# A change to a kernel

A Trainium2 kernel in raw Bass. Each change is traced through the code before it is run; then its result is given, and at the end why.

## The inputs

From the reference program:

~~~python
D_MODEL = 2048
BATCH = 1
SEQ = 512
DEPTH = 1
DEC_BATCH = 1
DEC_SEQ = 64
PAST_LEN = 256
CHUNK = 64
N_META = 16
EPS = 1e-6
MLSTM_H = 8
MLSTM_DH = 128
MLSTM_W = MLSTM_H * MLSTM_DH
HGRN_H = 4
HGRN_DK = 128
HGRN_DV = 128
HGRN_W = HGRN_H * HGRN_DV
RWKV_H = 8
RWKV_DH = 64
RWKV_W = RWKV_H * RWKV_DH
RWKV_RANK_W = 64
RWKV_RANK_A = 64
RWKV_GN_EPS = 64e-5
N_BRANCH = 3
A_SIZES = (MLSTM_W, MLSTM_W, MLSTM_W, MLSTM_H, MLSTM_H, MLSTM_W, MLSTM_W)
B_SIZES = (HGRN_H * HGRN_DK, HGRN_H * HGRN_DK, HGRN_W, HGRN_W)
C_SIZES = (RWKV_W, RWKV_W, RWKV_W, RWKV_RANK_W, RWKV_RANK_A, RWKV_W)
G_SIZES = (D_MODEL,) * N_BRANCH
A_COLS = sum(A_SIZES)
B_COLS = sum(B_SIZES)
C_COLS = sum(C_SIZES)
G_COLS = sum(G_SIZES)
N_IN = A_COLS + B_COLS + C_COLS + G_COLS
kernel_name = 'hybrid_mlstm_hgrn2_rwkv7_stream_step'
~~~

The reference program's inputs, by name, type and shape:

~~~text
x_prompt: float32 [1, 512, 2048]
x_sample: float32 [1, 64, 2048]
state_mlstm_C: float32 [1, 1, 8, 128, 128]
state_mlstm_n: float32 [1, 1, 8, 128]
state_mlstm_m: float32 [1, 1, 8]
state_hgrn_S: float32 [1, 1, 4, 128, 128]
state_rwkv_S: float32 [1, 1, 8, 64, 64]
cache_rwkv_shift: float32 [1, 1, 1, 2176]
meta_tokens: float32 [16, 2048]
norm_pre: float32 [1, 2048]
norm_post: float32 [1, 2048]
w_in: float32 [1, 2048, 15504]
mlstm_b_i: float32 [1, 8]
mlstm_b_f: float32 [1, 8]
mlstm_norm: float32 [1, 1024]
hgrn_lb_logits: float32 [1, 512]
hgrn_norm: float32 [1, 512]
rwkv_mu: float32 [1, 2176]
rwkv_w0: float32 [1, 512]
rwkv_w_up: float32 [1, 64, 512]
rwkv_a0: float32 [1, 512]
rwkv_a_up: float32 [1, 64, 512]
rwkv_k_k: float32 [1, 512]
rwkv_k_a: float32 [1, 512]
rwkv_r_k: float32 [1, 512]
rwkv_gn_g: float32 [1, 512]
rwkv_gn_b: float32 [1, 512]
w_proj_a: float32 [1, 1024, 2048]
w_proj_b: float32 [1, 512, 2048]
w_proj_c: float32 [1, 512, 2048]
w_out: float32 [1, 2048, 2048]
~~~

## The kernel

This version passes the check below. Parts that the changes do not touch are left out, as marked.

~~~python
from contextlib import ExitStack
import numpy as np
import concourse.bass as bass
from concourse import mybir
F32 = mybir.dt.float32
F32R = mybir.dt.float32r
ALU = mybir.AluOpType
ACT = mybir.ActivationFunctionType
AX = mybir.AxisListType
P = 128
D = 2048
KT = D // P
NS, NM, NP = 64, 16, 512
T = NS + NM + NP
HALF = T // 2
# ... lines 16 to 21 left out
C0 = NS + NM
NCH = 5
START = [0] + [C0 + P * c for c in range(4)]
# ... lines 25 to 28 left out
NH_A, NH_B, NP_C = 8, 4, 4
# ... lines 30 to 42 left out
N_G = NH_A * A_GATES + C_LEFT + B_LEFT
PLAIN = 6
N_PAIRS = (N_G - PLAIN) // 2 + NH_A
# ... lines 46 to 91 left out
    last = [n for n in range(PRODUCTS * p + m) if row_slot(n // PRODUCTS, n % PRODUCTS) == row_slot(p, m)]
# ... lines 93 to 104 left out
def constants():
    s, t = np.arange(P)[:, None], np.arange(P)[None]
    apart = (s < NS) == (t < NS)
    live = apart & (s < C0) & (t < C0)
    full = {"ident": np.eye(P), "blocks": s // 64 == t // 64}
    masks = {
# ... lines 111 to 115 left out
        "carry": np.tile(~np.isin(np.arange(T), [0, NS] + START[1:]), (P, 1)),
    }
    at = {}
# ... lines 119 to 153 left out
class Steps:
    def __init__(self, sem, names):
        self.sem, self.names, self.next = sem, names.split(), 0
        assert len(set(self.names)) == len(self.names)
    def after(self, i, step):
        return self.sem, i * len(self.names) + (self.names.index(step) + 1)
    def done(self, instruction, step):
        assert self.names[self.next % len(self.names)] == step, step
        self.next += 1
        return instruction.then_inc(self.sem, 1)
STEPS = {
# ... lines 165 to 173 left out
    "mlstm_vector": """
        scalars n0 v_rows v_weighted decay_args probs state1 state2 state3 state4 states inside
# ... lines 176 to 178 left out
    "mlstm_tensor": """
        k_turned v_turned scores updates inside carried h_turned states_turned""",
    "mlstm_pool": """
        masked h_mean h_rstd""",
    "rwkv_vector": """
# ... lines 184 to 190 stand in the diff
        t1 t2 t3 t4 z_exp t5 tk out0 out1 out2 out3 out4
        y_squares y_log y_rstd state_out""",
    "rwkv_tensor": """
        ranks kk_lengths kk_turned bE_turned kE_turned bu_ uk_ yb_ yk_ turned0 au1 du1 v_turned turned1 au2 du2 turned2 au3
        du3 turned3 au4 du4 turned4 au5 du5 uk_v bonus_sums turned5 au6 du6 solved u_carried0 y_part0 state_part0 u_carried1 state_part1 y_part1
        u_carried2 state_part2 y_part2 u_carried3 state_part3 y_part3 u_carried4 state_part4 y_part4
        y_sums states_turned y_square_sums""",
    "rwkv_pool": """
        unit_blocks square_zeros""",
    "hgrn_vector": """
        logit logit0 soft_inv softmax bound rest f1 f2 f3 f k log_copy log_sums end_args args0 scaled0 args1
        ends khat meta_from_zero masked7 scaled1 args2 masked0 scaled2 args3 masked1 scaled3 args4 masked2
        scaled4 args5 masked3 scaled5 args6 masked4 scaled6 masked5 masked6 state1 state2 state3 state4
        states z1 z2 gate o_unit y""",
# ... lines 205 to 222 left out
    "row_adds": """
        c11 u2 u5 u3 c22 c21 c12""",
# ... lines 225 to 271 left out
def build(nc, x_all, w_stream, full_in, masks_in, vecs_in, low_in, c0_in, hgrn_s0, rwkv_s0, norm_post,
          y_prompt, y_sample, c_p, n_p, m_p, hs_p, rs_p, sh_p, c_s, n_s, m_s, hs_s, rs_s, sh_s):
    ctx = ExitStack()
    with ctx:
        def sb(name, cols, dt=F32, rows=P):
            return ctx.enter_context(nc.sbuf_tensor(name, [rows, cols], dt))
        def sem(name):
            return ctx.enter_context(nc.semaphore(name))
        def steps(name):
            return Steps(sem(name), STEPS[name])
# ... lines 282 to 300 left out
        eends, bend = sb("rwkv_end_decays", 8), sb("hgrn_end_decays", 8)
# ... lines 302 to 311 left out
        bra, brb = br
        ident = full[:, CONST_AT["ident"][0]:CONST_AT["ident"][1]]
# ... lines 314 to 334 left out
        def halves(bank, n=HALF):
            return bank[:, :].rearrange("p (b n) -> p b n", b=2)[:, :, 0:n]
        def split2(v):
            return v.rearrange("p (b n) -> p b n", b=2)
        def prompt_part(bank):
            return bank[:, :].rearrange("p (b n) -> p b n", b=2)[:, :, 64:320]
        def shift_in(act, f, n, dst, tile_done, evac_done):
            act.wait_ge(tile_done, n + 1)
            src = acc[SLOT_OF(n)]
            f(dst[:, 1:NS + 1], src[:, 0:NS], ACT.Copy)
            f(dst[:, NS + 2:C0 + 2], src[:, 832:848], ACT.Copy)
            return f(split2(dst[:, C0 + 2:T + 2]), prompt_part(src), ACT.Copy).then_inc(evac_done, 1)
        w_here = [sem(f"weights_loaded{k}") for k in range(2)]
        hi_done, lo_done = sem("weights_hi_done"), sem("weights_lo_done")
        tile_done, evac_done = sem("tile_product_done"), sem("tile_evacuated")
        consts_here, masks_here, vecs_here = sem("constants_loaded"), sem("masks_loaded"), sem("vectors_loaded")
        gates_out = [sem(f"gate_rows_stored{b}") for b in range(2)]
        y_out = sem("branch_rows_stored")
        x_here = [sem(f"x_rows_loaded{t}") for t in range(5)]
        x_sums, x_means, x_rstd = sem("x_sums_done"), sem("x_means_done"), sem("x_rstd_done")
        x_scaled = sem("x_rows_scaled")
        early_hi, early_lo = sem("first_blocks_hi_done"), sem("first_blocks_lo_done")
        second_hi = sem("second_tile_pieces_hi_done")
        x_turned, x_hi, x_lo = sem("x_turned"), sem("x_hi_done"), sem("x_lo_done")
        cv = Carver()
# ... lines 360 to 362 left out
        def given(t, rows):
            pieces = []
            for a, b, at in ((0, NS, 0), (NS, KEPT, C0), (KEPT, T, NS)):
# ... lines 366 to 372 left out
        cv = Carver()
        GI, XF, AB, LF, BC, MR, MT = (cv(T) for _ in range(7))
# ... lines 375 to 382 left out
        cv = Carver(10 * T)
        aq, ak, av = (cv(T) for _ in range(3))
# ... lines 385 to 404 left out
        at = 6 * KH * TH
        cv = Carver(at)
        S1, S2 = cv(D // 2), cv(D // 2)
        u5_row, u3_row = cv(TH), cv(TH)
        cv = Carver(n_scr - 4 * 2 * TH)
        assert cv.at >= mlstm_end
        corner_tmp = [cv(2 * TH, 2, TH) for _ in range(4)]
        cv = Carver(at + D)
# ... lines 413 to 415 left out
        cv = Carver()
        saved = [cv(KH * TH, KH, TH) for _ in range(2)]
        p1_row, u2_row = ybuf[:, 0:TH], ybuf[:, TH:KEPT]
        row_banks = [b[:, o:o + TH] for b in (acc[0], acc[1], bra) for o in (0, 512)]
        KLO, KHI, TLO, THI = slice(0, KH), slice(KH, KT), slice(0, TH), slice(TH, KEPT)
        def corner(k, t):
            return xh[:, k, t], xl[:, k, t]
        cv = Carver()
        cz, cvv, bon, rh = (cv(T) for _ in range(4))
# ... lines 425 to 429 left out
        x1_sums = cv.at
        ca, LL, kk, cb, ctmp = (cv(T) for _ in range(5))
        x2 = cv.at
        kkh, bh, kh, bE, kE = (cv(T) for _ in range(5))
# ... lines 434 to 441 stand in the diff
        TKT = cv(640, 5, 128)
        assert cv.at <= x1_rows
        cv = Carver(x1_rows)
        UU = cv(640, 10, 64)
# ... lines 446 to 448 left out
        cv = Carver(x1_sums)
# ... lines 450 to 454 left out
        cv = Carver(x2)
# ... lines 456 to 461 left out
        SLOTS = [(brb, P * k) for k in range(8)] + [(bra, 768), (bra, 896)]
        cv = Carver(x2)
        yc, ysq, yv = cv(T), cv(T), cv(T)
        pv = pk[:, 0:PAIR_VECS + 4]
        cv = Carver()
        bz, bez, EE = (cv(T) for _ in range(3))
        on = cv(5 * 128, 5, 128)
        BST = cv(7 * 128, 7, 128)
        to_the_end = cv.at
        bef, bep, bq, bk, bv, AL, khat, qhat = (cv(T) for _ in range(8))
# ... lines 472 to 479 left out
        cv = Carver(n_scr - KT * KEPT)
# ... lines 481 to 485 left out
        cv = Carver()
        gin = cv(6 * KEPT, 2, 3, KEPT)
        gs = cv(3 * KEPT, 3, KEPT)
        mz = [cv(KEPT) for _ in range(3)]
        assert cv.at <= n_scr - KT * KEPT
        cv = Carver()
# ... lines 492 to 501 left out
        def wanted_rows(a, b):
            cuts = [(lo, hi, to) for lo, hi, to in ((a, min(b, NS), y_sample), (max(a, NS), b, y_prompt)) if lo < hi]
            return [(lo - a, hi - a, to[lo:hi, :] if to is y_sample else to[lo - NS:hi - NS, :]) for lo, hi, to in cuts]
        squares = pk_all[:, 4:8, :].rearrange("p a b -> p (a b)")[:, 0:5 * KT].rearrange("p (t n) -> p t n", t=5)
        ranks_in = sem("rank_weights_loaded")
        state_in, rwkv_in, hgrn_in, states_out = sem("mlstm_state_loaded"), sem("rwkv_state_loaded"), sem("hgrn_state_loaded"), sem("states_stored")
        y_here = [sem(f"branch_rows_loaded{k}") for k in range(3)]
        g_here = [sem(f"gate_rows_loaded{k}") for k in range(2)]
        shift_out = sem("shift_rows_stored")
# ... lines 511 to 516 stand in the diff
        USED_AT = [sum(m not in (7, 11, KT - 1) for m in range(k + 1)) for k in range(KT)]
        USED_PER_PAIR = USED_AT[KT - 1]
        out_sums = [sem(f"y_sums_done{p}") for p in range(2)]
        out_means = [sem(f"y_means_done{p}") for p in range(2)]
        out_rstd = [sem(f"y_rstd_done{p}") for p in range(2)]
        rows_done, stored = sem("y_rows_done"), sem("y_rows_stored")
        res_here = [sem(f"residual_loaded{k}") for k in range(5)]
# ... lines 524 to 528 left out
        R_ = {k: steps(f"row_{k}") for k in ("hi", "lo", "sums", "products", "copies", "adds", "sigmoids", "gates")}
        T_ = {k: steps(f"corner_{k}") for k in ("sums", "hi", "early_lo", "late_lo")}
        T1_ = {k: steps(f"first_corner_{k}") for k in ("sums", "hi", "lo")}
        q_here = [sem(f"weight_quarters_loaded{q}") for q in range(4)]
        corner_saved, corner_free, corner_back = sem("corner_saved"), sem("corner_free"), [sem(f"corner_loaded{m}") for m in range(2)]
        h_here, y_gated = sem("unit_rows_loaded"), sem("gated_rows_stored")
        corner_hi, corner_lo = sem("corner_hi_back"), sem("corner_lo_back")
        E_ = {k: steps(k) for k in ("shift_vector", "shift_tensor", "shift_scalar")}
        P_ = {k: steps(k) for k in ("merge_vector", "merge_scalar", "merge_tensor")}
        OUT_ = [{k: steps(f"{name}_{k}") for k in ("vector", "scalar", "tensor")} for name in ("out", "again")]
# ... lines 539 to 542 left out
        def _(sp):
# ... lines 544 to 622 left out
            def gated_out(i):
                sp.wait_ge(*R_["gates"].after(i, "y"))
                sp.dma_start(yspill[i], gbuf[1][:, 0:KEPT]).then_inc(y_gated, 16)
            for p in range(N_PAIRS):
# ... lines 627 to 643 left out
                if i is None:
                    if p and out_gates(p - 1) is not None:
                        gated_out(out_gates(p - 1))
                    sp.wait_ge(*R_["adds"].after(p, "c21"))
                    sp.dma_start(graw[gate_row(pair_gates(p)[1])], gbuf[1][:, 0:KEPT]).then_inc(gates_out[1], 16)
                    sp.wait_ge(*R_["adds"].after(p, "c12"))
                    sp.dma_start(graw[gate_row(pair_gates(p)[0])], gbuf[0][:, 0:KEPT]).then_inc(gates_out[0], 16)
                else:
                    sp.wait_ge(*R_["gates"].after(i, "silu"))
                    sp.dma_start(side_row, yspill[i]).then_inc(h_here, 16)
            next_load(C_N)
            for i in range(NP_C):
                for j in range(C_RUN):
# ... lines 657 to 661 left out
                    if j == 1:
                        if i:
                            sp.wait_ge(*C_["rwkv_tensor"].after(i - 1, "bonus_sums"))
                        for h in range(2):
                            sp.dma_start(r_in[0:64, 64 * h:64 * h + 64], rwkv_s0[2 * i + h]).then_inc(rwkv_in, 16)
# ... lines 667 to 717 left out
            with looped(sp, 0, KT // 2 - 1) as i:
                for j in range(2):
                    next_load(Num(PROJ_N, 2, i, j + 1), ahead=LATE)
                    jj = sp.snap(i * 2 + (j + 2))
                    sp.wait_ge(*P_["merge_scalar"].after(i, f"gates{j}"))
# ... lines 723 to 735 left out
            def rows_out(t, h):
                a, b = ROW_TILES[t][3:5]
                for lo, hi, to in wanted_rows(a, b):
                    sp.dma_start(to[:, half_cols(h)], YT[lo:hi, t, half_cols(h)]).then_inc(stored, 16)
# ... lines 740 to 771 left out
        def _(pe):
            mm = nc.tensor.matmul
            turn = nc.tensor.transpose
# ... lines 775 to 907 left out
            def turn_h(i):
                pe.wait_ge(*vt.after(i, "h_unit"))
                for c in (1, 2, 3, 4, 0):
                    o = psum_col(c)
                    n = P if c else NS
                    last = turn(brb[:, o:o + n], hn[0:n, c, :], ident[0:n, 0:n])
                pt.done(last, "h_turned")
                for m in range(2):
                    last = turn(bra[:, P * m:P * m + P], AST[:, 5 + m, 0:P], ident)
                pt.done(last, "states_turned")
# ... lines 918 to 933 left out
            def turn_n():
                pe.wait_ge(*vt.after(NH_A - 1, "y"))
                pe.wait_ge(*at.after(NH_A - 1, "state_out"))
                A2["norm_rows_tensor"].done(turn(bra[0:16, 0:P], nout[:, :, :].rearrange("p a b -> p (a b)"), ident), "n_turned")
# ... lines 938 to 944 left out
            def row_product(p, name, operand, x):
                m = STEPS["row_products"].split().index(name)
                slot, bank = row_slot(p, m), row_banks[row_bank(p, m)]
                pe.wait_ge(*R_["lo"].after(p, operand))
                for k in range(KH):
                    w = slice(P * k, P * k + P)
                    for a, b in ((q_hi, x[0]), (q_hi, x[1]), (q_lo, x[0])):
                        last = mm(bank, a[slot][:, w], b[:, k, :], start=(k == 0 and a is q_hi and b is x[0]), stop=(k == KH - 1 and a is q_lo))
                R_["products"].done(last, name)
            added = R_["adds"].after
            pe.wait_ge(evac_done, G_AT + PLAIN - 1)
            for p in range(N_PAIRS):
# ... lines 957 to 959 left out
                if p:
                    pe.wait_ge(*added(p - 1, "u2"))
# ... lines 962 to 973 left out
                if p:
                    pe.wait_ge(*added(p - 1, "u3"))
# ... lines 976 to 978 left out
                if p:
                    pe.wait_ge(*added(p - 1, "c12"))
# ... lines 981 to 983 left out
            pe.wait_ge(*added(N_PAIRS - 1, "c21"))
            pt, vt, at, gt = (C_[k] for k in ("rwkv_tensor", "rwkv_vector", "rwkv_scalar", "rwkv_pool"))
            for i in range(NP_C):
                def N(j, i=i):
                    return C_N + C_RUN * i + j
                def ranks():
# ... lines 990 to 994 left out
                    pe.wait_ge(*R_["adds"].after(N_PAIRS - 1, "c12"))
                    for h in range(2):
                        for m, bank in enumerate(br):
                            r = slice(64 * m, 64 * m + 64)
                            last = mm(bank[:, 512 * h:512 * h + HALF], low_w[r, :], low[r, HALF * h:HALF * h + HALF], start=True, stop=True)
# ... lines 1000 to 1003 left out
                        last = mm(bra[:, 512 * h:512 * h + HALF], blocks, ctmp[:, HALF * h:HALF * h + HALF], start=True, stop=True)
                    pt.done(last, "kk_lengths")
                def bonus():
                    pe.wait_ge(rwkv_in, 32 * i + 32)
# ... lines 1008 to 1014 stand in the diff
                def span(c):
                    return slice(START[c], START[c] + P)
                def turn_to_rows(src, bank, step, ready):
                    pe.wait_ge(*vt.after(i, ready))
                    for c in range(NCH):
                        last = turn(bank[:, P * c:P * c + P], src[:, span(c)], ident)
                    pt.done(last, step)
                def pairs(lhs, rhs, step, free):
                    pe.wait_ge(*vt.after(i, "rh" if step == "yb_" else "kh"))
                    for f in free:
                        pe.wait_ge(*f)
                    for c in range(NCH):
                        for r, bank in zip(halves64, br):
                            last = mm(bank[:, P * c:P * c + P], lhs[r, span(c)], rhs[r, span(c)], start=True, stop=True)
                    pt.done(last, step)
                UNITS = [(2 * j + m, m) for j in range(5) for m in range(2)] + [(2 * j + m, 1 - m) for j in range(5) for m in range(2)]
                QUARTERS = [(2 * j + m, m ^ across) for j in range(5) for across in range(2) for m in range(2)]
                def place(q, m, crossed):
                    half, n = (q % 2, 5 * m + q // 2) if crossed else (m, q)
                    return halves64[half], n
                def a_d(lv, crossed):
                    for q, m in QUARTERS if crossed else UNITS:
                        r, (to, n) = halves64[m], place(q, m, crossed)
                        first = DD1[r, q, :].rearrange("p (b two w) -> p b two w", two=2, w=1 << lv)[:, :, 0, :]
                        last = mm(bra[to, JOIN_AT + 32 * n:JOIN_AT + 32 * n + 32], AT[r, q, r], first, start=True, stop=True)
                    pt.done(last, f"au{lv}")
                def d_a_d(lv, crossed):
                    for q, m in QUARTERS if crossed else UNITS:
                        r, (at_, n) = halves64[m], place(q, m, crossed)
# ... lines 1044 to 1047 left out
                def level_a_d(lv):
                    if lv == 1:
                        pe.wait_ge(*at.after(i, "t0"))
                    elif lv == LEVELS - 1:
                        pe.wait_ge(*vt.after(i, "state0"))
# ... lines 1053 to 1074 left out
                def turn_pairs(lv):
                    for j in range(5):
                        last = turn(brb[:, P * j:P * j + P], DD1[:, 2 * j:2 * j + 2, :].rearrange("p q n -> p (q n)"), ident)
                    pt.done(last, f"turned{lv}")
                def turn_squares(src, lv):
                    for k, (bank, o) in enumerate(SLOTS):
                        w = (k - 1) % 10
                        last = turn(bank[:, o:o + P], src[:, w:w + 2, :].rearrange("p q n -> p (q n)"), ident)
# ... lines 1083 to 1086 left out
                def w1():
                    pe.wait_ge(*vt.after(i, "inv5"))
                    for q in range(10):
                        c, h = q % 5, q // 5
                        for r in halves64:
                            last = mm(bra[r, 64 * q:64 * q + 64], KTm[:, q, r], vT[:, c, 64 * h:64 * h + 64], start=True, stop=True)
                    pt.done(last, "uk_v")
                def solved():
                    pe.wait_ge(*vt.after(i, "inv6"))
                    for q in range(10):
                        for r in halves64:
                            mm(bra[r, 64 * q:64 * q + 64], DDT[:, q, r], W1[:, q, :], start=True, stop=True)
                    for c in range(NCH):
                        for h, r in enumerate(halves64):
                            last = mm(brb[r, P * c:P * c + P], kkT[:, c, r], DDT[:, 5 * h + c, :], start=True, stop=True)
                    pt.done(last, "solved")
                def from_state(c):
                    pe.wait_ge(*vt.after(i, "tv" if c == 0 else f"state{c}"))
# ... lines 1105 to 1124 stand in the diff
                        pt.done(last, f"state_part{c}")
                    def output():
                        L, n = LEN[c], (NS if c == 0 else P)
                        for h, r in enumerate(heads):
                            mm(brb[r, 640 * h:640 * h + L], vT[0:L, c, r], KM[0:L, 5 * h + c, 0:L], start=True, stop=False)
# ... lines 1130 to 1136 stand in the diff
                        output()
                        end_state()
                    else:
                        end_state()
                        pe.wait_ge(*at.after(i, f"out{c - 1}"))
                        output()
                def means():
                    pe.wait_ge(*vt.after(i, "state5"))
# ... lines 1145 to 1147 left out
                    pt.done(last, "y_sums")
                def variances():
                    pe.wait_ge(*at.after(i, "y_squares"))
                    for h in range(2):
                        last = mm(brb[:, 512 * h:512 * h + HALF], blocks, ysq[:, HALF * h:HALF * h + HALF], start=True, stop=True)
# ... lines 1153 to 1159 stand in the diff
                    pe.wait_ge(*at.after(i, ready))
                    turn_to_rows(src, bank, step, when)
                plan = [
                    (2, lambda: turn_to_rows(kkh, bra, "kk_turned", "kkh")),
                    (4, lambda: turn_to_rows(bE, brb, "bE_turned", "bE")),
                    (5, lambda: turned_again("kk_rows", kE, bra, "kE_turned", "kE")),
                ]
                free = (at.after(i, "bE_rows"), at.after(i, "kE_rows"))
                for block, name, lhs, rhs in ((7, "bu", bh, kkh), (10, "uk", kh, kkh), (13, "yb", bh, rh), (16, "yk", kh, rh)):
                    plan.append((block, lambda name=name, lhs=lhs, rhs=rhs, free=free: pairs(lhs, rhs, f"{name}_", free)))
# ... lines 1170 to 1176 left out
                plan += [(39, w1), (39, bonus), (46, solved)]
                block = 48
                for c in range(NCH):
# ... lines 1180 to 1184 left out
            for i in range(NH_B):
                def N(j, i=i):
                    return B_N + B_RUN * i + j
                def turn_rows(src, bank, step):
                    for c in range(NCH):
                        last = turn(bank[0:LEN[c], P * c:P * c + P], src[:, START[c]:START[c] + LEN[c]], ident)
                    pt.done(last, step)
                sides = [slice(0, 64), slice(64, 128)]
                def half_pairs(k, q, o):
                    for c in range(NCH):
                        for h, r in enumerate(sides):
                            tok = slice(START[c] + 64 * h, START[c] + 64 * h + 64)
                            last = mm(brb[r, o + 64 * c:o + 64 * c + 64], k[:, tok], q[:, tok], start=True, stop=True)
                    return last
                def level_pairs(lv):
# ... lines 1200 to 1204 left out
                    else:
                        for c in range(1, NCH):
                            last = mm(brb[0:64, 64 * c:64 * c + 64], qk[:, START[c]:START[c] + 64], qk[:, START[c] + 64:START[c] + P], start=True, stop=True)
# ... lines 1208 to 1213 left out
                def updates():
                    pe.wait_ge(*at.after(i, "v_rows"))
                    mm(bra[:, 0:P], khtok[0:NS, 0, :], vbtok[0:NS, 0, :], start=True, stop=True)
                    for c in range(1, NCH):
                        last = mm(bra[:, P * c + P:P * c + 2 * P], khtok[:, c, :], vbtok[:, c, :], start=True, stop=True)
                    last = mm(bra[:, P:2 * P], khtok[NS:C0, 0, :], vbtok[NS:C0, 0, :], start=True, stop=True)
                    pt.done(last, "updates")
                def outputs():
                    pe.wait_ge(*vt.after(i, "states"))
                    pe.wait_ge(hgrn_in, 16 * i + 16)
                    for c in range(NCH):
                        n, o = LEN[c], slice(P * c, P * c + P)
                        mm(brb[0:n, o], qhat[:, START[c]:START[c] + n], BST[:, c, :], start=True, stop=False)
                        last = mm(brb[0:n, o], PS[0:n, c, 0:n], vbtok[0:n, c, :], start=False, stop=True)
                    pt.done(last, "outputs")
                def turn_o():
                    pe.wait_ge(*vt.after(i, "o_unit"))
                    for c in (1, 2, 3, 4, 0):
                        o = psum_col(c)
                        n = P if c else NS
                        last = turn(bra[:, o:o + n], on[0:n, c, :], ident[0:n, 0:n])
# ... lines 1235 to 1250 left out
            E_["shift_tensor"].done(turn(brb[0:64, 0:P], shpad[:, :], ident), "shift_turned")
# ... lines 1252 to 1318 left out
        def _(act):
# ... lines 1320 to 1329 left out
            def plain(n, dst):
                f(split2(dst[:, 0:KEPT]), source(n), ACT.Copy).then_inc(evac_done, 1)
# ... lines 1332 to 1336 left out
            def in_order(n, dst, scale=1.0, meta=True):
                act.wait_ge(tile_done, n + 1)
                placed(dst, acc[SLOT_OF(n)], ACT.Copy, meta=meta, scale=scale).then_inc(evac_done, 1)
# ... lines 1340 to 1365 left out
            placed(XF[0:8, :], acc[0], ACT.Copy, rows=slice(32, 40)).then_inc(evac_done, 1)
# ... lines 1367 to 1390 left out
            def state_out(i, stores=None):
                act.wait_ge(*G.after(i, "states_turned"))
# ... lines 1393 to 1438 left out
            def row_hi(p, name):
# ... lines 1440 to 1449 left out
                if free:
                    act.wait_ge(R_["products"].sem, free)
# ... lines 1452 to 1454 left out
            def first_row(p):
                act.wait_ge(*R_["products"].after(p, "p1"))
                if p:
                    act.wait_ge(*R_["adds"].after(p - 1, "u2"))
# ... lines 1459 to 1477 left out
            def sigmoid_z(i):
                act.wait_ge(*R_["adds"].after(2 * i + 1, "c21"))
                if i:
                    act.wait_ge(*R_["gates"].after(i - 1, "y"))
                R_["sigmoids"].done(f(side_row, gbuf[1][:, 0:KEPT], ACT.Sigmoid), "z")
            def sigmoid_o(i):
                act.wait_ge(*R_["adds"].after(2 * i + 1, "c12"))
                R_["sigmoids"].done(f(gbuf[0][:, 0:KEPT], gbuf[0][:, 0:KEPT], ACT.Sigmoid), "o")
            for p in range(N_PAIRS):
                top = p == N_PAIRS - 1
# ... lines 1488 to 1498 left out
                if top:
                    row_hi(p, "s3")
                    act.wait_ge(R_["products"].sem, PRODUCTS * p + 4)
# ... lines 1502 to 1518 left out
            with looped(act, 0, NP_C) as i:
# ... lines 1520 to 1526 left out
                f(split2(LL), halves(bra), ACT.Exp, scale=-1.0, bias=pv[:, 16:17])
                S.done(f(split2(ca), halves(brb), ACT.Exp, scale=-1.0, bias=pv[:, 17:18]), "rank_exps")
# ... lines 1529 to 1531 left out
                f(rh, LL, ACT.Exp)
# ... lines 1533 to 1539 left out
                S.done(f(ctmp, ctmp, ACT.Ln, scale=float(2 ** 20)), "kk_log")
                act.wait_ge(*S.after(i, "kk_log"))
                S.done(f(ctmp, ctmp, ACT.Exp, scale=-0.5, bias=tenln2[:, 0:1]), "kk_rsqrt")
                shift_in(act, f, N(1), PB[1], tile_done, evac_done)
                def rows_of(dst, bank, after, step):
# ... lines 1545 to 1552 stand in the diff
                shift_in(act, f, N(2), PB[0], tile_done, evac_done)
                split_hi(N(4))
                def squares_out(dst, lv):
                    for m, to, k in ((1, 0, 0), (1, 8, 8), (0, 0, 1), (0, 7, 8), (0, 9, 0)):
                        bank, o = SLOTS[k]
                        n = 2 if k == 8 else 8 if m else 7 if k else 1
                        r = slice(64 * m, 64 * m + 64)
                        src = bank[r, o:o + P * n].rearrange("p (q two s) -> p q two s", q=n, two=2)[:, :, m, :]
                        last = f(dst(r, slice(to, to + n)), src, ACT.Copy)
# ... lines 1562 to 1567 left out
                rows_of(vT, brb, "v_turned", "v_rows")
# ... lines 1569 to 1583 left out
                S.done(f(TKT[:, :, :].rearrange("p a b -> p (a b)"), brb[:, 0:5 * P], ACT.Copy), "tk")
                for c in range(NCH):
                    act.wait_ge(*G.after(i, f"y_part{c}"))
                    for h in range(2):
                        r = slice(64 * h, 64 * h + 64)
                        last = f(ysb[r, START[c]:START[c] + LEN[c]], brb[r, 640 * h:640 * h + LEN[c]], ACT.Copy)
# ... lines 1590 to 1597 left out
                S.done(f(split2(yv), halves(brb), ACT.Ln, scale=1.0 / 64, bias=gn_eps[:, 0:1]), "y_log")
                act.wait_ge(*S.after(i, "y_log"))
                S.done(f(yv, yv, ACT.Exp, scale=-0.5), "y_rstd")
                act.wait_ge(*G.after(i, "states_turned"))
# ... lines 1602 to 1614 left out
            def head(i, last_head=False):
# ... lines 1616 to 1635 left out
                def rows_of(dst, after, step):
                    act.wait_ge(*G.after(i, after))
                    f(dst[0:C0, 0, :], bra[0:C0, 0:P], ACT.Copy)
                    S.done(f(dst[:, 1:5, :].rearrange("p a b -> p (a b)"), bra[:, P:5 * P], ACT.Copy), step)
# ... lines 1640 to 1642 left out
                rows_of(khtok, "k_turned", "k_rows")
# ... lines 1644 to 1676 left out
            def gates(i, j):
# ... lines 1678 to 1729 left out
        def _(dve):
# ... lines 1731 to 1821 left out
            def head(N, i, stores=None):
                def own(step):
                    dve.wait_ge(*V.after(i, step))
# ... lines 1825 to 1850 left out
                V.done(v.tensor_copy(AST[:, 1, :], bra[:, 129:258]), "state1")
# ... lines 1852 to 1911 left out
            def corners(c):
# ... lines 1913 to 1916 left out
                def own(step):
                    dve.wait_ge(*S.after(c, step))
# ... lines 1919 to 1975 left out
                R_["gates"].done(v.scalar_tensor_tensor(out=gbuf[1][:, 0:KEPT], in0=gbuf[1][:, 0:KEPT], scalar=vecs[:, norm:norm + 1],
                                                        in1=side_row, op0=ALU.mult, op1=ALU.mult), "silu")
            def both_gates(i):
                dve.wait_ge(*R_["sigmoids"].after(i, "o"))
                dve.wait_ge(*R_["gates"].after(i, "silu"))
                add(gbuf[1][:, 0:KEPT], gbuf[1][:, 0:KEPT], gbuf[0][:, 0:KEPT], ALU.mult, R_["gates"], "both")
                dve.wait_ge(*R_["gates"].after(i, "both"))
# ... lines 1983 to 2011 left out
            for p in range(N_PAIRS):
# ... lines 2013 to 2021 left out
                if p:
                    dve.wait_ge(*R_["adds"].after(p - 1, "c12"))
# ... lines 2024 to 2035 left out
                dve.wait_ge(*R_["adds"].after(p, "u2"))
# ... lines 2037 to 2047 left out
                dve.wait_ge(*R_["adds"].after(p, "u3"))
# ... lines 2049 to 2060 left out
            with looped(dve, 0, NP_C) as i:
                def N(j):
                    return Num(C_N, C_RUN, i, j)
                def own(step):
                    dve.wait_ge(*V.after(i, step))
# ... lines 2066 to 2125 left out
                v.tensor_copy(eends[:, 0:2], rh[:, NS - 1:C0:NM])
                V.done(v.tensor_copy(eends[:, 2:6], rh[:, C0 + P - 1:T:P]), "end_decays")
                own("end_decays")
                tt(rh, rh, cr, ALU.mult, "rh")
                V.done(v.scalar_tensor_tensor(out=bon, in0=cr, scalar=pv[:, R_K:R_K + 1], in1=ck, op0=ALU.mult, op1=ALU.mult), "bonus_terms")
                halves64 = [slice(0, 64), slice(64, 128)]
                def masked(dst, h, name, bank, after, step):
                    m = masks[:, CONST_AT[name][0]:CONST_AT[name][0] + 5 * P]
                    dve.wait_ge(*G.after(i, after))
                    tt(dst[:, 5 * h:5 * h + 5, :].rearrange("p a b -> p (a b)"), bank[:, 0:5 * P], m, ALU.mult, step)
# ... lines 2136 to 2169 left out
                for m, r in enumerate(halves64):
# ... lines 2171 to 2184 left out
                for lv in range(1, LEVELS):
                    dve.wait_ge(*G.after(i, f"au{lv}"))
                    lower_parts(lv)
                    if lv == LEVELS - 1:
                        V.done(v.reciprocal(ybuf[:, HALF_Z:T], ybuf[:, HALF_Z:T]), "z2")
# ... lines 2190 to 2193 left out
                        mixed(cz, PB[1], DD, pv[:, MU + 3:MU + 4], V, i, "z")
                    elif lv == 5:
                        dve.wait_ge(*G.after(i, "uk_v"))
                        own("z")
# ... lines 2198 to 2204 stand in the diff
                        V.done(v.reciprocal(ybuf[:, 0:HALF_Z], ybuf[:, 0:HALF_Z]), "z2_part")
                    elif lv == LEVELS - 1:
                        own("z2")
                        tt(cz, cz, ybuf[:, :], ALU.mult, "gate")
                        split_lo(N(5))
                dve.wait_ge(*G.after(i, "solved"))
                V.done(v.tensor_copy(TV[:, :, :].rearrange("p q n -> p (q n)"), bra[:, 0:640]), "tv")
                own("tv")
                ut = utok.rearrange("p a b -> p (a b)")
                for c in range(NCH):
                    n = NS if c == 0 else P
                    dve.wait_ge(*G.after(i, f"u_carried{c}"))
                    if c:
# ... lines 2218 to 2233 stand in the diff
                own("state5")
                dve.wait_ge(*S.after(i, "y_rstd"))
                tt(yc, yc, yv, ALU.mult, "y_unit")
                own("y_unit")
# ... lines 2238 to 2243 left out
                tt(ybuf[:, NS:KEPT], yc[:, C0:T], cz[:, C0:T], ALU.mult, "y")
# ... lines 2245 to 2254 left out
            def head(i, last_head=False):
                def N(j):
                    return B_N + B_RUN * i + j
                def own(step):
                    dve.wait_ge(*V.after(i, step))
                def regions(lv):
                    if lv < 4:
                        return [(0, T)]
                    return [(0, NS), (C0, T)] if lv < 6 else [(C0, T)]
# ... lines 2264 to 2276 left out
                v.memset(bq[:, NS:C0], 0.0)
# ... lines 2278 to 2311 left out
                v.tensor_tensor(khat[:, NS:C0], AL[:, C0 - 1:C0].to_broadcast([P, NM]), AL[:, NS:C0], ALU.subtract)
                V.done(v.tensor_tensor(khat[:, C0:T].rearrange("p (c n) -> p c n", c=4), AL[:, C0 + P - 1:T:P].unsqueeze(2).to_broadcast([P, 4, P]),
                                       AL[:, C0:T].rearrange("p (c n) -> p c n", c=4), ALU.subtract), "end_args")
# ... lines 2315 to 2328 left out
                def level_masked(lv):
# ... lines 2330 to 2333 left out
                    bank = brb[:, o:o + 5 * 64].rearrange("p (c n) -> p c n", c=5)
# ... lines 2335 to 2377 left out
                V.done(v.tensor_copy(BST[:, 1, :], bra[:, P:2 * P]), "state1")
# ... lines 2379 to 2387 left out
                V.done(v.tensor_scalar(ez, ez, 1.0, None, ALU.add), "z1")
# ... lines 2389 to 2391 left out
                V.done(v.scalar_tensor_tensor(out=gz, in0=gz, scalar=lbv[:, 5:6], in1=ez, op0=ALU.mult, op1=ALU.mult), "gate")
# ... lines 2393 to 2412 left out
            def merged(i, j, n, between=None):
                row = dve.snap(i * 2 + j) if not isinstance(i, int) else 2 * i + j
                z = ZF[:, bass.ds(row, 1), :].rearrange("p a t -> p (a t)")
                dve.wait_ge(*S.after(i, f"gates{j}"))
                for b in range(3):
                    if between:
                        between(b)
                    if b < 2:
                        dve.wait_ge(*G.after(i, f"proj{b}_{j}"))
                    else:
                        dve.wait_ge(tile_done, n + 1)
                    dst = mz[b]
# ... lines 2425 to 2502 left out
        def _(pool):
# ... lines 2504 to 2528 left out
            g.memset(aq[:, NS:C0], 0.0)
# ... lines 2530 to 2535 left out
            with looped(pool, 0, NH_A) as i:
                m = mask("causal")
                pool.wait_ge(*Sc.after(i, "decays"))
                g.tensor_tensor(WW[0:C0, 0, 0:C0], WW[0:C0, 0, 0:C0], m[0:C0, 0:C0], ALU.mult)
                Q.done(g.tensor_tensor(WW[:, 1:5, :], WW[:, 1:5, :], m[:, P:2 * P].unsqueeze(1).to_broadcast([P, 4, P]), ALU.mult), "masked")
                pool.wait_ge(*V.after(i, "h_var"))
                Q.done(g.tensor_tensor(smA[:, 4, :], smA[:, 3, :], eps[:, :].to_broadcast([P, NCH]), ALU.add), "h_mean")
# ... lines 2543 to 2548 stand in the diff
                each = masks[:, unit:unit + 64].unsqueeze(1).to_broadcast([P, 10, 64])
                Q.done(g.tensor_tensor(EE0[:, 0:10, :], each, each, ALU.mult), "unit_blocks")
                Q.done(g.memset(DDT[:, :, :], 0.0), "square_zeros")
            G, V, Sc, Q = (B_[k] for k in ("hgrn_tensor", "hgrn_vector", "hgrn_scalar", "hgrn_pool"))
            for i in range(NH_B):
# ... lines 2554 to 2556 left out
                Q.done(g.tensor_tensor(bss[:, 1, :], small[:, 48:53], minus_half[:, :].to_broadcast([P, NCH]), ALU.pow), "o_rstd")
# ... lines 2558 to 2573 left out
def _columns():
    aq, ak, av, ao, az = 0, 1024, 2048, 3088, 4112
    b, c, g = 5136, 7184, 9360
    at, gate = [None, c + 1536], 0
    for i in range(NH_A):
        at += [x + P * i for x in (ak, av, aq, ao, az)]
        at += [g + P * (gate + k) for k in range(A_GATES)]
        gate += A_GATES
    for i in range(NP_C):
        at += [c + x + P * i for x in (512, 0, 1024, 1664)]
        at += [g + P * (gate + k) for k in range(C_GATES)]
        gate += C_GATES
    for i in range(NH_B):
        at += [b + x + P * i for x in (512, 0, 1024, 1536)]
        at += [g + P * (gate + k) for k in range(B_GATES)]
        gate += B_GATES
    assert len(at) == PROJ_AT and gate == 3 * KT
# ... lines 2591 to 2593 left out
def kernel(**inputs):
# ... lines 2595 to 2598 left out
    gates = np.zeros((D, P), np.float32)
    gates[:, 0:8] = w_in[:, 3072:3080]
    gates[:, 32:40] = w_in[:, 3080:3088]
    w_proj = np.concatenate([a["w_proj_a"][0], a["w_proj_c"][0], a["w_proj_b"][0]], 0)
    tiles = [_tile(gates, 0) if c is None else _tile(w_in, c) for c in _columns()]
# ... lines 2604 to 2640 left out
    return tuple(r.results[0][f"out_{k}"] for k, _ in _OUTS)
~~~

## The check

Each version is built for the chip and then run in the instruction-level simulator with its race detector on. The run must end, and the outputs must be finite and agree with the reference within bounds. A version can fail by a data race, a semaphore race, a deadlock, NaN or inf, wrong values, a read of memory that it has not written, or a refusal by the build. The simulator fills memory that was never written with NaN and refuses most reads of bytes that still belong to an earlier tile.

## Change 1, to the kernel above

~~~diff
--- before.py
+++ after.py
@@ -184,7 +184,7 @@
         vectors negated streams_apart ranks1 decay log_decay log_sums log_decay_sums k_step k kk_raw a kk_floor
         k_factor k_new kk kkh b bE kE bh kh r_step r end_decays rh bonus_terms bu0 bu1 uk0 uk1 yb0 yb1 low0
         yk0 yk1 inv0_part inv0 v_step v low1 inv1 low2 inv2 low3 inv3 low4 inv4 z_step z low5 inv5_part inv5
-        w1 bonus state0 z1 z2_part low6 z2 inv6 gate tv u0 state1 u1 state2 u2 state3 u3 state4 u4 state5
+        w1 bonus state0 z1 z2_part low6 z2 inv6 gate tv u0 state1 sample_state u1 state2 u2 state3 u3 state4 u4 state5
         y_centred y_unit y_affine y_bonus y""",
     "rwkv_scalar": """
         rank_exps decay_exps kk_squares kk_log kk_rsqrt kk_rows bE_rows kE_rows t0 v_rows
@@ -434,8 +434,11 @@
         x3 = cv.at
         BM = cv(10 * 128, 10, 128)
         KM = cv(10 * 128, 10, 128)
-        kkT, bET, kET, vT = (cv(5 * 128, 5, 128) for _ in range(4))
-        RST = cv(7 * 64, 7, 64)
+        kkT, vT = (cv(5 * 128, 5, 128) for _ in range(2))
+        bET, kET = (cv(6 * 128, 6, 128) for _ in range(2))
+        DIAG = [cv(128), cv(128)]
+        RST_END = cv(2 * 64, 2, 64)
+        rwkv_end = cv.at
         r_in = pk_all[:, 0:4, :].rearrange("p a b -> p (a b)")
         cv = Carver(x1)
         W1 = cv(640, 10, 64)
@@ -511,6 +514,7 @@
         m_stored, m_here = sem("maxima_stored"), sem("head_maxima_loaded")
         joins_begun, masks_begun, pairs_begun = sem("joins_begun"), sem("masks_begun"), sem("pairs_begun")
         x_used = sem("x_blocks_used")
+        zero_keys, zero_states = sem("zero_rwkv_key_rows"), sem("zero_rwkv_state_blocks")
         y_hi, y_split, z_hi, z_split = sem("branch_hi_done"), sem("branch_split"), sem("merged_hi_done"), sem("merged_split")
         post_here = sem("norm_post_loaded")
         y_used = sem("branch_rows_used")
@@ -1008,7 +1012,7 @@
                     pe.wait_ge(*at.after(i, "t4"))
                     for h in range(2):
                         mm(brb[:, 512 * h:512 * h + HALF], blocks, bon[:, HALF * h:HALF * h + HALF], start=True, stop=True)
-                    last = turn(brb[:, 896:960], r_in[0:64, :], ident[0:64, 0:64])
+                    last = turn(brb[:, 896:1024], r_in, ident)
                     pt.done(last, "bonus_sums")
                 halves64 = [slice(0, 64), slice(64, 128)]
                 late = [(h, c) for h in range(2) for c in range(1, NCH)]
@@ -1105,20 +1109,16 @@
                     if c == 0:
                         pe.wait_ge(*at.after(i, "tk"))
                     n = LEN[c]
-                    for h in range(2):
-                        r = slice(64 * h, 64 * h + 64)
-                        last = mm(bra[0:n, 512 * h:512 * h + 64], TKT[r, c, 0:n], RST[r, c, :], start=True, stop=True)
-                    pt.done(last, f"u_carried{c}")
+                    pt.done(mm(bra[0:n, 0:P], TKT[:, c, 0:n], DIAG[c % 2], start=True, stop=True), f"u_carried{c}")
                 def to_state(c):
                     ut = utok.rearrange("p a b -> p (a b)")
                     heads = [slice(0, 64), slice(64, 128)]
                     def end_state():
                         for r in heads:
                             if c == 0:
-                                mm(bra[r, 768:832], bET[0:NS, c, r], ut[0:NS, r], start=True, stop=False)
-                                mm(bra[r, 768:832], kET[0:NS, c, r], vT[0:NS, c, r], start=False, stop=True)
-                                mm(bra[r, 256:320], bET[NS:C0, c, r], ut[NS:C0, r], start=True, stop=False)
-                                last = mm(bra[r, 256:320], kET[NS:C0, c, r], vT[NS:C0, c, r], start=False, stop=True)
+                                for stream, o in ((0, 768), (5, 256)):
+                                    mm(bra[r, o:o + 64], bET[0:C0, stream, r], ut[0:C0, r], start=True, stop=False)
+                                    last = mm(bra[r, o:o + 64], kET[0:C0, stream, r], vT[0:C0, c, r], start=False, stop=True)
                             else:
                                 mm(bra[r, 768:832], bET[:, c, r], ut[:, r], start=True, stop=False)
                                 last = mm(bra[r, 768:832], kET[:, c, r], vT[:, c, r], start=False, stop=True)
@@ -1130,7 +1130,7 @@
                         for h, r in enumerate(heads):
                             mm(brb[r, 640 * h:640 * h + L], ut[0:L, r], BM[0:L, 5 * h + c, 0:L], start=False, stop=False)
                         for h, r in enumerate(heads):
-                            last = mm(brb[r, 640 * h:640 * h + n], RST[r, c, :], rh[r, START[c]:START[c] + n], start=False, stop=True)
+                            last = mm(brb[r, 640 * h:640 * h + n], DIAG[c % 2][:, r], rh[:, START[c]:START[c] + n], start=False, stop=True)
                         pt.done(last, f"y_part{c}")
                     pe.wait_ge(*vt.after(i, f"u{c}"))
                     if c == 0:
@@ -1153,7 +1153,7 @@
                     pt.done(last, "y_square_sums")
                 def turn_states():
                     pe.wait_ge(*vt.after(i, "y_centred"))
-                    pt.done(turn(bra[:, 0:P], RST[:, 5:7, :].rearrange("p a b -> p (a b)"), ident), "states_turned")
+                    pt.done(turn(bra[:, 0:P], RST_END[:, :, :].rearrange("p a b -> p (a b)"), ident), "states_turned")
                 product(N(0), {0: [lambda: pe.wait_ge(corner_hi, 1), lambda: pe.wait_ge(corner_lo, 1)], 15: [ranks]}, order=[*range(KH, KT), *range(KH)])
                 product(N(1), {9: [lengths]})
                 def turned_again(ready, src, bank, step, when):
@@ -1545,8 +1545,14 @@
                     act.wait_ge(*G.after(i, after))
                     S.done(f(dst[:, :, :].rearrange("p a b -> p (a b)"), bank[:, 0:5 * P], ACT.Copy), step)
                 rows_of(kkT, bra, "kk_turned", "kk_rows")
-                rows_of(bET, brb, "bE_turned", "bE_rows")
-                rows_of(kET, bra, "kE_turned", "kE_rows")
+                def keys_of(dst, bank, after, step):
+                    act.wait_ge(*G.after(i, after))
+                    act.wait_ge(zero_keys, 4)
+                    f(dst[0:NS, 0, :], bank[0:NS, 0:P], ACT.Copy)
+                    f(dst[NS:C0, 5, :], bank[NS:C0, 0:P], ACT.Copy)
+                    S.done(f(dst[:, 1:5, :].rearrange("p a b -> p (a b)"), bank[:, P:5 * P], ACT.Copy), step)
+                keys_of(bET, brb, "bE_turned", "bE_rows")
+                keys_of(kET, bra, "kE_turned", "kE_rows")
                 split_hi(N(3))
                 act.wait_ge(*V.after(i, "r"))
                 last_rows(0, PB[1])
@@ -2198,7 +2204,9 @@
                         V.done(v.tensor_copy(W1[:, :, :].rearrange("p q n -> p (q n)"), bra[:, 0:640]), "w1")
                         dve.wait_ge(*G.after(i, "bonus_sums"))
                         V.done(v.tensor_tensor(split2(bon), halves(brb), split2(cvv), ALU.mult), "bonus")
-                        V.done(v.tensor_copy(RST[:, 0, :], brb[:, 896:960]), "state0")
+                        dve.wait_ge(zero_states, 2)
+                        v.tensor_copy(DIAG[0][0:64, 0:64], brb[0:64, 896:960])
+                        V.done(v.tensor_copy(DIAG[0][64:128, 64:128], brb[64:128, 896:960]), "state0")
                         dve.wait_ge(*S.after(i, "z_exp"))
                         V.done(v.tensor_scalar(ybuf[:, :], ybuf[:, :], 1.0, None, ALU.add), "z1")
                         own("z1")
@@ -2218,16 +2226,26 @@
                         dve.wait_ge(*G.after(i, f"y_part{c - 1}"))
                     if c == 0:
                         v.tensor_scalar(ut[NS:C0, 0:P].rearrange("p (h n) -> p h n", h=2), TV[NS:C0, 0:6:5, :], -1.0, None, ALU.mult)
-                    V.done(v.scalar_tensor_tensor(out=ut[0:n, 0:P].rearrange("p (h n) -> p h n", h=2), in0=halves(bra, 64)[0:n], scalar=-1.0,
+                    V.done(v.scalar_tensor_tensor(out=ut[0:n, 0:P].rearrange("p (h n) -> p h n", h=2), in0=bra[0:n, 0:P].rearrange("p (h n) -> p h n", h=2), scalar=-1.0,
                                                   in1=TV[0:n, c:c + 6:5, :], op0=ALU.mult, op1=ALU.subtract), f"u{c}")
                     dve.wait_ge(*G.after(i, f"state_part{c}"))
                     if c == 0:
-                        v.scalar_tensor_tensor(out=RST[:, 6, :], in0=RST[:, 0, :], scalar=eends[:, 0:1], in1=bra[:, 768:832], op0=ALU.mult, op1=ALU.add)
-                        V.done(v.tensor_copy(RST[:, 1, :], bra[:, 256:320]), "state1")
+                        for r in halves64:
+                            last = v.tensor_copy(DIAG[1][r, r], bra[r, 256:320])
+                        V.done(last, "state1")
+                        for r in halves64:
+                            last = v.scalar_tensor_tensor(out=RST_END[r, 1, :], in0=DIAG[0][r, r], scalar=eends[r, 0:1], in1=bra[r, 768:832],
+                                                          op0=ALU.mult, op1=ALU.add)
+                        V.done(last, "sample_state")
                     else:
                         own(f"state{c}")
-                        V.done(v.scalar_tensor_tensor(out=RST[:, c + 1, :], in0=RST[:, c, :], scalar=eends[:, c + 1:c + 2],
-                                                      in1=bra[:, 768:832], op0=ALU.mult, op1=ALU.add), f"state{c + 1}")
+                        if c == 1:
+                            own("sample_state")
+                        for r in halves64:
+                            to = DIAG[(c + 1) % 2][r, r] if c < NCH - 1 else RST_END[r, 0, :]
+                            last = v.scalar_tensor_tensor(out=to, in0=DIAG[c % 2][r, r], scalar=eends[r, c + 1:c + 2], in1=bra[r, 768:832],
+                                                          op0=ALU.mult, op1=ALU.add)
+                        V.done(last, f"state{c + 1}")
                 split_lo(N(6))
                 dve.wait_ge(*G.after(i, "y_sums"))
                 V.done(v.scalar_tensor_tensor(out=split2(yc), in0=halves(bra), scalar=-1.0 / 64, in1=split2(ysb), op0=ALU.mult, op1=ALU.add), "y_centred")
@@ -2543,6 +2561,13 @@
                 pool.wait_ge(*Q.after(i, "h_mean"))
                 Q.done(g.tensor_tensor(smA[:, 5, :], smA[:, 4, :], minus_half[:, :].to_broadcast([P, NCH]), ALU.pow), "h_rstd")
             G, V, Sc, Q = (C_[k] for k in ("rwkv_tensor", "rwkv_vector", "rwkv_scalar", "rwkv_pool"))
+            pool.wait_ge(*R_["adds"].after(N_PAIRS - 1, "c12"))
+            pool.wait_ge(*R_["gates"].after(NH_A - 1, "y"))
+            for keys in (bET, kET):
+                g.memset(keys[NS:C0, 0, :], 0.0).then_inc(zero_keys, 1)
+                g.memset(keys[0:NS, 5, :], 0.0).then_inc(zero_keys, 1)
+            for state in DIAG:
+                g.memset(state, 0.0).then_inc(zero_states, 1)
             with looped(pool, 0, NP_C) as i:
                 pool.wait_ge(*G.after(i, "yk_"))
                 unit = CONST_AT["levels"][0] + 64 * (LEVELS - 1)
~~~

### Trace

1. The hunks in order.
- Step list: `sample_state` joins `rwkv_vector` after `state1`.
- Carving: `bET`, `kET` grow from 5 to 6 slots. `RST` (448 columns) gives way to `DIAG` (2 × 128) and `RST_END` (128).
- New semaphores `zero_keys`, `zero_states`.
- `bonus`: the transpose takes all of `r_in` into `brb[:, 896:1024]` instead of `r_in[0:64, :]` into `brb[:, 896:960]`.
- `from_state`: one matmul with `DIAG[c % 2]` into `bra[0:n, 0:P]`.
- `end_state` for c = 0: rows `0:C0`, slots 0 and 5, into `bra` columns 768 and 256.
- `output`: the last matmul uses `DIAG[c % 2][:, r]` with all partitions of `rh`.
- `turn_states` reads `RST_END`.
- ScalarE: `keys_of` replaces `rows_of` for `bET`, `kET`.
- VectorE: `state0` goes into the diagonal blocks of `DIAG[0]`; the state chain alternates over `DIAG`.
- GpSimd: six memsets before the loop.

2. Step counts. `Steps.after` derives values from the name list. VectorE issues `u0`, `state1`, `sample_state`, `u1`, which matches the new list, so the assertion in `done` holds. `zero_keys` gets 2 × 2 = 4 increments against `wait_ge(zero_keys, 4)`. `zero_states` gets 2 against a wait for 2. Both values stay reached for trips 1 to 3.

3. Shape of the new transpose. `r_in = pk_all[:, 0:4, :].rearrange("p a b -> p (a b)")`. The shape of `pk_all` is left out. The old transpose took `r_in[0:64, :]` with `ident[0:64, 0:64]` and wrote `brb[:, 896:960]`, 128 partitions by 64 columns, so `r_in` has 128 columns. The slice `[:, 0:4, :]` spans all partitions, and the new call pairs it with the 128 × 128 `ident`. The output is 128 × 128 in columns 896 to 1023, bytes 3584 to 4095 of `brb`, inside its second bank. The shapes fit.

4. Who writes the bytes the new transpose reads? It now reads partitions 0 to 127 of `r_in`. The printed writer is `sp.dma_start(r_in[0:64, 64 * h:64 * h + 64], rwkv_s0[2 * i + h]).then_inc(rwkv_in, 16)` for h = 0, 1. That fills partitions 0 to 63, columns 0 to 127, and `pe.wait_ge(rwkv_in, 32 * i + 32)` covers it: 32 at i = 0, 128 at i = 3. Partitions 64 to 127 get no write from this DMA. The diff adds none either: the memsets touch only `bET`, `kET` and `DIAG`.

5. Other printed uses of the same tensor. `squares = pk_all[:, 4:8, :]...` lies in slots 4 to 7, outside `r_in`. `pv = pk[:, 0:PAIR_VECS + 4]` names `pk`, whose definition and loader are left out, so nothing printed places it in slots 0 to 3. On the printed lines, partitions 64 to 127 of `pk_all[:, 0:4, :]` have no writer before `bonus` at i = 0. The transpose therefore reads 64 × 128 × 4 = 32 KiB of unwritten SBUF on the first trip, on every schedule.

6. Where those values go. Input partition p lands in output column 896 + p, so partitions 64 to 127 land in columns 960 to 1023. The new readers take `brb[0:64, 896:960]` and `brb[64:128, 896:960]`, the same data as before. `halves(brb)` reads columns 0 to 295 and 512 to 807, with HALF = 592 / 2 = 296. Taken as data movement, the NaN fill stays in columns nobody reads. The Trainium skill, in TensorE: Matmul & The Clock Gate, describes a transpose as a matmul in transpose mode against an identity. Taken as that product, NaN times zero would reach columns 896 to 959 and then `DIAG[0]`. The read of unwritten bytes comes first in both readings.

7. Do the memsets race with earlier users of the scratch? They stand behind `pool.wait_ge(*R_["adds"].after(N_PAIRS - 1, "c12"))` and the wait on the last `gates` step `y`. Lines that fix the region's offset `x3`, and some of its earlier occupants, are left out. These two waits close the row phase on VectorE. The memsets are disjoint from each other: `keys[NS:C0, 0, :]` is partitions 64 to 79, `keys[0:NS, 5, :]` is partitions 0 to 63. GpSimd writes SBUF only, with start partitions 0 and 64. Net growth is 256 + 256 + 128 − 448 = 192 columns; the total cannot be formed.

8. `keys_of` and `end_state` at c = 0. ScalarE writes slot 0 rows 0 to 63, slot 5 rows 64 to 79, and slots 1 to 4 whole. TensorE reads rows 0 to 79 of slots 0 and 5, each row written by ScalarE or zeroed. Stream 0 sums the sample rows only and stream 5 the meta rows only, as the old slices did. `ut[0:C0]` is written by the `tensor_scalar` on rows 64 to 79 and by `u0` on rows 0 to 63. Column 768 is in the second bank and column 256 in the first, and each group opens with `start=True`. The sums agree with the old ones.

9. `from_state`. `TKT[:, c, 0:n]` against a block-diagonal `DIAG` gives head 0 in columns 0 to 63 and head 1 in columns 64 to 127, matching the new `in0=bra[0:n, 0:P]` view. These columns overlap `bra[:, 0:640]`, which `tv` copies; c = 0 waits on `tv`. For c = 1 to 4 the wait on `state{c}` follows `u{c-1}`, the previous reader. `tv` also comes after `state0` in VectorE's count, so `DIAG[0]` is ready. In `output`, `DIAG[c % 2][:, r]` is zero outside rows r, which selects the right head of `rh`.

10. Reuse of `DIAG`. `state2` (c = 1) writes `DIAG[0]`. Its readers are `u_carried0`, `y_part0` and `sample_state`. VectorE waits on `y_part0` before `u1`, and `own("sample_state")` covers its own read. `state3` (c = 2) writes `DIAG[1]`, read by `y_part1`, which is waited for at c = 2. `state4` writes `DIAG[0]` after the wait on `y_part2`. At c = 4 the target is `RST_END[r, 0, :]`. The next trip's `state0` waits on `bonus_sums`, a later TensorE step than `y_part4`.

11. Does `sample_state` finish reading `bra[r, 768:832]` before TensorE rewrites it? `from_state(1)` waits only on `state1` and writes the first bank, while `sample_state` reads the second bank. The Trainium skill, in PSUM — Partial Sum Buffer, ties collisions to one bank and quadrant and reports different banks as clean. The rewrite of column 768 comes after `pe.wait_ge(*vt.after(i, f"u{c}"))` with `u1`, a count past `sample_state`. SBUF operands `DIAG[0][r, r]` and `eends[r, 0:1]` start on the same partition.

12. Weighing. The semaphore counts, the `DIAG` chain and the PSUM banks close on quoted waits. The one open item is the widened transpose of `r_in`, whose partitions 64 to 127 have no printed writer. It is met in `bonus` at i = 0 on every schedule, ahead of any NaN it could cause. A writer in the omitted lines would turn this into a pass. On the printed lines the forecast is a read of memory never written.

Verdict before the run: it reads memory that it has not written, or goes out of bounds (chance of passing: 42 in 100).

### Result

The version failed with a data race.

~~~text
RaceCondition: Serialization hazard (Pool instruction with Q7 core 0 writing SBUF partitions 64-79 then Pool instruction with Q7 core 4 writing SBUF partitions 64-79): the earlier instruction is Pool instruction #67 and engine Pool is only synchronized with Pool instructions through #64 when the current instruction issues; two Q7 cores both reading, or both writing, the same 16 SBUF partitions at the same time can corrupt data and hang the Pool engine (seen on trn2 hardware). Make the Pool engine wait for the earlier instruction's completion before it issues the current one.
Earlier instruction:
I-20500 :  PL Memset out=[dt.float32@scratch_set+1114613:[[17168, 16], [1, 128]]] mode=Const constant=0  update:S[zero_rwkv_key_rows]++1
Current instruction:
I-20502 :  PL Memset out=[dt.float32@scratch_set+16629:[[17168, 128], [1, 128]]] mode=Const constant=0  update:S[zero_rwkv_state_blocks]++1
~~~

## Trying a fix

The message names two GpSimd memsets in flight together. The earlier starts 16629 − 768 = 15861 columns into partition 64 (1114613 = 64 × 17168 + 15861) and covers 16 partitions: `keys[NS:C0, 0, :]` for `kET`, one six-slot tile before `DIAG[0]`. Cores are counted from the start partition, so core 0 writes partitions 64-79. The current one is `g.memset(state, 0.0)` on `DIAG[0]`, from partition 0, where core 4 writes them. Different columns do not help. The same `keys` line for `bET` conflicts alike. The change's `for state in DIAG` loop sets this off, with no wait before it. One repair is to make GpSimd wait for the key memsets. `zero_keys` already counts all four; later printed GpSimd operands start at partition 0, so one wait there serves.

~~~diff
--- before.py
+++ after.py
@@ -2567,4 +2567,5 @@
                 g.memset(keys[NS:C0, 0, :], 0.0).then_inc(zero_keys, 1)
                 g.memset(keys[0:NS, 5, :], 0.0).then_inc(zero_keys, 1)
+            pool.wait_ge(zero_keys, 4)
             for state in DIAG:
                 g.memset(state, 0.0).then_inc(zero_states, 1)
~~~

All four increments of `zero_keys` precede the wait in program order and none depends on it, so it ends at 4 without deadlock, and the memsets of `DIAG` start after core 0 has finished. The two `DIAG` memsets and the loop's operands use equal start partitions. No step count or space total moves. The main risk is the transpose of the whole `r_in` in `bonus`, whose upper 64 partitions have no printed writer; a left-out load of `pk_all` would likely cover them. Chance of passing: 73 in 100.

The patched version passed the check.

The run confirms that one `pool.wait_ge(zero_keys, 4)` ends the reported hazard and that nothing behind it fails the check; the patched version was not run on a chip. This is a cure. It gives up the overlap of the key memsets with those of `DIAG`, including the slot 5 memsets, which share cores with `DIAG` and needed no wait. The forecast's "likely" load of `pk_all` guesses at left-out lines; the pass shows only that the wider read is accepted. The printed lines show no further place to mend.

## Why change 1 failed

The deciding rule is that two Q7 cores must not both read, or both write, the same 16 partitions at once, even at different bytes, and that a core is counted from the operand's start partition. It comes from the message. The Trainium skill, in GPSIMD Engine Reference, adds that consecutive Pool instructions are no barrier between cores. Before the change the printed GpSimd operands start at partition 0, so each group of 16 partitions kept its core. Harm on a chip rests on the message, which reports corruption and hangs seen on trn2.

The trace in hindsight. Step 7 visited the place and closed it wrongly: "The memsets are disjoint from each other". It compared the partition ranges of the two key memsets, left the full-height `DIAG` memsets out of the comparison, and did not ask which Q7 core writes each range, though it noted "start partitions 0 and 64".

Steps 5 and 12 are false in expecting an unwritten read. The patched version keeps `turn(brb[:, 896:1024], r_in, ident)` and passed, so that read is no fault under the check; a writer of partitions 64 to 127 likely stands in lines left out. Step 5 itself conceded that the loader of `pk` is omitted, so "on every schedule" went beyond the printed lines. Step 6 rests on the same claim in "The read of unwritten bytes comes first in both readings". Step 12 is also false in calling the widened transpose "the one open item": the order of the Pool memsets was open too, so a writer in the omitted lines could not by itself "turn this into a pass".

To carry over. When a change adds GpSimd compute instructions with no wait between them, adjacent or not, compare the partition ranges and start partitions of what they read and of what they write, not only their bytes: a write starting at partition 64 followed by a full-height write was refused for sharing partitions 64-79 across two Q7 cores.
